# A change to a kernel

A Trainium2 kernel in Tile for eight cores. Each change is traced through the code before it is run; then its result is given, and at the end why.

## The inputs

From the reference program:

~~~python
D_MODEL = 1024
BATCH = 1
SEQ = 512
DEPTH = 2
GRID_W = 64
CTX_LEN = 256
EPS = 1e-6
N_MOD = 6
ATTN_HEADS = 8
ATTN_KV_HEADS = 2
HEAD_DIM = 64
AXIS_DIM = HEAD_DIM // 2
ROPE_THETA = 10000.0
Q_BLOCK = 128
SSM_HEADS = 8
SSM_HEAD_DIM = 64
SSM_D_INNER = SSM_HEADS * SSM_HEAD_DIM
SSM_GROUPS = 2
SSM_STATE = 64
SSM_CONV_W = 3
SSM_CHUNK = 128
SSM_CONV_DIM = SSM_D_INNER + 2 * SSM_GROUPS * SSM_STATE
Q_DIM = ATTN_HEADS * HEAD_DIM
KV_DIM = ATTN_KV_HEADS * HEAD_DIM
IDX_K = Q_DIM
IDX_V = IDX_K + KV_DIM
IDX_Z = IDX_V + KV_DIM
IDX_XBC = IDX_Z + SSM_D_INNER
IDX_DT = IDX_XBC + SSM_CONV_DIM
IN_PROJ_DIM = IDX_DT + 2 * SSM_HEADS
MIX_OUT_DIM = Q_DIM + SSM_D_INNER
SC_CONV_W = 3
FFN_HIDDEN = -(-(8 * D_MODEL) // (3 * 256)) * 256
N_EVEN = (DEPTH + 1) // 2
N_ODD = DEPTH // 2
kernel_name = "hybrid_gqa_ssd_shortconv_dit_block"
~~~

The reference program's inputs, by name, type and shape, before any split over the cores:

~~~text
x: bfloat16 [1, 512, 1024]
c: bfloat16 [1, 1024]
ctx: bfloat16 [1, 256, 1024]
c_ctx: bfloat16 [1024]
ada_w: bfloat16 [2, 1024, 6144]
ada_b: bfloat16 [2, 6144]
norm_mix: bfloat16 [2, 1024]
norm_ffn: bfloat16 [2, 1024]
ffn_w_gate: bfloat16 [2, 1024, 2816]
ffn_w_up: bfloat16 [2, 1024, 2816]
ffn_w_down: bfloat16 [2, 2816, 1024]
hy_w_in: bfloat16 [1, 1024, 2064]
hy_q_norm: bfloat16 [1, 64]
hy_k_norm: bfloat16 [1, 64]
hy_conv_w: bfloat16 [1, 3, 768]
hy_conv_b: bfloat16 [1, 768]
hy_dt_bias: bfloat16 [1, 2, 8]
hy_a_log: bfloat16 [1, 2, 8]
hy_d_skip: bfloat16 [1, 8]
hy_ssm_norm: bfloat16 [1, 512]
hy_w_out: bfloat16 [1, 1024, 1024]
sc_w_in: bfloat16 [1, 1024, 3072]
sc_conv_w: bfloat16 [1, 3, 1024]
sc_w_out: bfloat16 [1, 1024, 1024]
final_norm: bfloat16 [1024]
~~~

## The kernel

This version passes the check below. Parts that the changes do not touch are left out, as marked.

~~~python
import numpy as np
import concourse.bass as bass
from concourse import mybir
BF = mybir.dt.bfloat16
F32 = mybir.dt.float32
AF = mybir.ActivationFunctionType
OP = mybir.AluOpType
AX = mybir.AxisListType
NWARM = 12
G8 = [list(range(8))]
EPS = 1e-6
ALL = ("core_a", "core_b", "hbm")
SHARE = {
    "YOA": "wo", "YOB": "sco", "H2A": "H", "wgu1": "wa2", "wd1": "wa1", "scw": "W", "H3A": "H1A", "H3B": "H1B",
    "part0A": "pT", "slots0A": "wa0", "part0B": "rope", "slots0B": "sel",
    "part1A": "pT", "slots1A": "wa0", "part1B": "rope", "slots1B": "sel",
    "sgA": "rq", "sgB": "vds", "gbs": "qc1", "usA": "qg", "usB": "WG", "yoA": "qc2", "yoB": "rs", "MB": "tmp0",
    "hidA": "qsq", "hidB": "bxT", "x3A": "x0A", "x3B": "x0B",
}
def input_shard_spec():
    return {
# ... lines 22 to 32 left out
def rope_tables():
    t = np.arange(512)
    row, col = (t // 64).astype(np.float32), (t % 64).astype(np.float32)
    inv = (1.0 / (10000.0 ** (np.arange(0, 32, 2, dtype=np.float32) / np.float32(32)))).astype(np.float32)
    ang = np.concatenate([row[:, None] * inv, col[:, None] * inv], -1).astype(np.float32)
    f = (np.arange(128) % 64) // 2
    return np.concatenate([np.cos(ang).T[f], np.sin(ang).T[f]], 1).astype(np.float32)
def constants():
    i = np.arange(128)
    upper = (i[:, None] <= i[None, :]).astype(np.float32)
# ... lines 43 to 56 stand in the diff
    rot = np.zeros((128, 128), np.float32)
    e = np.arange(0, 128, 2)
    rot[e + 1, e] = -1.0
    rot[e, e + 1] = 1.0
    up = i[:, None] <= i[None, :]
    lo = i[:, None] >= i[None, :]
    masks = [np.where(m, 0.0, -1e30).astype(np.float32) for m in (up, lo)]
    return np.concatenate([np.eye(128, dtype=np.float32), blk, rot] + masks, 1)
class InOrder:
    def __init__(self, tc, engine):
        self.tc, self.engine, self.strict = tc, engine, True
    def __getattr__(self, name):
        method = getattr(self.engine, name)
        def call(*args, **kwargs):
            ins = method(*args, **kwargs)
            return self.tc.keep_in_program_order(ins) if self.strict else ins
        return call
def kernel(tc, ins, outs):
    nc = tc.nc
    P = nc.gpsimd
    PE, V, S = InOrder(tc, nc.tensor), InOrder(tc, nc.vector), InOrder(tc, nc.scalar)
    PE.strict = False
    out = outs[0]
    np_bf = mybir.dt.np(BF)
    cst_d = nc.inline_tensor(np.ascontiguousarray(constants()), name="cst_table")
    sel_d = nc.inline_tensor(np.ascontiguousarray(row_selectors().astype(np_bf)), name="sel_table")
    rope_d = nc.inline_tensor(np.ascontiguousarray(rope_tables()), name="rope_table")
    csb_d = nc.inline_tensor(np.ascontiguousarray(small_constants().astype(np_bf)), name="csb_table")
    oh_d = nc.inline_tensor(np.eye(8, dtype=np.float32), name="onehot_table")
# ... lines 86 to 89 left out
    ):
        def T(shape, dt, name):
            return sb.tile(shape, dt, name=SHARE.get(name, name))
        def bank():
            return psa.tile([128, 512], F32, name="bank")
        def bankb():
            return psa.tile([128, 1024], BF, name="bank")
        def bank2():
            return psb.tile([128, 1024], F32, name="bank2")
        def table(name):
            S.preload_act_table_set(name)
        def warm(ps, n):
            for _ in range(n):
                tc.keep_in_program_order(PE.matmul(ps, onesb[:], warmb[:], start=True, stop=True))
        LOGEXP, SILU = "natural_log_exp_and_others", "silu_and_others"
        dma, dma2 = InOrder(tc, nc.sync).dma_start, S.dma_start
        def after(load, ins):
            tc.add_manual_dep(
                load.ins,
                ins.ins.name,
                mybir.DependencyInfo(mybir.DependencyClass.Sync, mybir.DependencyReason.DATA),
                reason="bulk load behind an exchange",
            )
        def gather(pieces, kind="repeat"):
            outs_ = [p[1] for p in pieces]
            with tc.collective(replica_groups=G8, shared_outs=outs_, sems=len(pieces)) as cc:
                for (make, o, i, pat), sem in zip(pieces, cc.sems):
                    if make is not None:
                        make()
                    inc = cc.remote_dma_broadcast_einops(o, i, remote_sem=sem, **{kind: pat})
                    cc.wait_inc(sem, inc, acquire=[o])
                return cc.last_trigger
        table(LOGEXP)
        wa0 = T([128, 2048], BF, "wa0")
        dma(out=wa0[:], in_=ins["ada_w"][0, :, 0:2048])
        cc2 = T([128, 2], BF, "cc2")
        dma2(out=cc2[:, 0:1], in_=ins["c"].rearrange("a p -> p a"))
        dma2(out=cc2[:, 1:2], in_=ins["c_ctx"].rearrange("(p a) -> p a", a=1))
        csbt = T([128, 640], BF, "csbt")
        dma2(out=csbt[:], in_=csb_d[:])
        xr = T([96, 1024], BF, "xr")
        dma(out=xr[64:96], in_=ins["ctx"][0])
        pid = nc.sync.partition_id()
        grp = pid // 4
        dma(out=xr[0:32], in_=ins["x"][0, bass.ds(pid * 32, 32), :])
        dma(out=xr[32:64], in_=ins["x"][0, bass.ds(pid * 32 + 256, 32), :])
        vec1 = T([128, 128], BF, "vec1")
        dma2(out=vec1[0:96], in_=ins["ada_b"].rearrange("l (r p) -> (l r) p", p=128))
        dma2(out=vec1[96:112], in_=ins["norm_mix"].rearrange("l (r p) -> (l r) p", p=128))
        dma2(out=vec1[112:128], in_=ins["norm_ffn"].rearrange("l (r p) -> (l r) p", p=128))
        wv = ins["hy_w_in"][0].rearrange("(k p) n -> p k n", p=128)
        W = T([128, 8, 450], BF, "W")
        dma(out=W[:, :, 0:64], in_=wv[:, :, bass.ds(pid * 64, 64)])
        dma(out=W[:, :, 64:128], in_=wv[:, :, bass.ds(grp * 64 + 512, 64)])
        dma(out=W[:, :, 128:192], in_=wv[:, :, bass.ds(grp * 64 + 640, 64)])
        vec2 = T([40, 128], BF, "vec2")
        V.memset(vec2[:], 1.0)
        cw = ins["hy_conv_w"][0]
        cb = ins["hy_conv_b"]
        dma(out=vec2[8:11, 0:64], in_=cw[:, bass.ds(grp * 64 + 512, 64)])
        dma(out=vec2[8:11, 64:128], in_=cw[:, bass.ds(pid * 64, 64)])
        dma(out=vec2[11:12, 0:64], in_=cb[:, bass.ds(grp * 64 + 512, 64)])
        dma(out=vec2[11:12, 64:128], in_=cb[:, bass.ds(pid * 64, 64)])
        dma(out=vec2[12:15, 0:64], in_=cw[:, bass.ds(grp * 64 + 640, 64)])
        dma(out=vec2[15:16, 0:64], in_=cb[:, bass.ds(grp * 64 + 640, 64)])
        dma(out=vec2[15:16, 64:128], in_=cb[:, bass.ds(grp * 64 + 640, 64)])
        dma(out=vec2[16:19], in_=ins["sc_conv_w"][0][:, bass.ds(pid * 128, 128)])
        P.dma_start(out=vec2[0:8], in_=ins["final_norm"].rearrange("(r p) -> r p", p=128))
        P.dma_start(out=vec2[19:20, 0:64], in_=ins["hy_q_norm"][:, :])
        P.dma_start(out=vec2[19:20, 64:128], in_=ins["hy_k_norm"][:, :])
        P.dma_start(out=vec2[32:40, 64:128], in_=ins["hy_ssm_norm"][0].rearrange("(r p) -> r p", p=64))
        bs = T([128, 8], BF, "bs")
        P.dma_start(out=bs[:, 0:2], in_=ins["hy_dt_bias"][0].rearrange("a b -> (a b)").partition_broadcast(128))
        P.dma_start(out=bs[:, 2:4], in_=ins["hy_a_log"][0].rearrange("a b -> (a b)").partition_broadcast(128))
        P.dma_start(out=bs[:, 4:5], in_=ins["hy_d_skip"][0].partition_broadcast(128))
        wdt = T([128, 8, 2, 8], BF, "wdt")
        w_first = dma(out=wdt[:].rearrange("p k d h -> p k (d h)"), in_=wv[:, :, 2048:2064])
        oh = T([128, 8], F32, "oh")
        dma(out=oh[:], in_=oh_d[bass.ds(pid, 1), :].rearrange("a b -> (a b)").partition_broadcast(128))
        dma(out=W[:, :, 194:258], in_=wv[:, :, bass.ds(grp * 64 + 1792, 64)])
        dma(out=W[:, :, 258:322], in_=wv[:, :, bass.ds(pid * 64 + 1280, 64)])
        dma(out=W[:, :, 322:386], in_=wv[:, :, bass.ds(grp * 64 + 1920, 64)])
        dma(out=W[:, :, 386:450], in_=wv[:, :, bass.ds(pid * 64 + 768, 64)])
        eyeb, blk, rotm, nfb, nbb = (csbt[:, i * 128 : i * 128 + 128] for i in range(5))
# ... lines 174 to 181 left out
        def rsqrt(dst, src, n):
            S.activation(dst, src, AF.Ln, bias=epst[0 : dst.shape[0]], scale=1.0 / n)
            S.activation(dst, dst, AF.Exp, scale=-0.5)
        ce = T([128, 2], F32, "ce")
        S.activation(ce[:], cc2[:], AF.Exp, scale=-1.0)
        V.tensor_scalar_add(ce[:], ce[:], 1.0)
# ... lines 188 to 193 stand in the diff
        rsx = T([96, 1], F32, "rsx")
        rsqrt(rsx[:], ssx[:], 1024)
        dfull = T([96, 96], F32, "dfull")
        V.tensor_scalar(dfull[:], eyeb[0:96, 0:96], rsx[:], None, OP.mult)
# ... lines 198 to 208 stand in the diff
        xnv = xn[:].rearrange("p (k t) -> p k t", k=8)
        for k in range(8):
            for h in range(2):
                PE.matmul(xnv[:, k, 0:96], xr[:, k * 128 : k * 128 + 128], dhl[:, h, :], start=(h == 0), stop=(h == 1))
        vT = T([128, 128], F32, "vT")
        tp = bankb()
        PE.transpose(tp[:, 0:128], vec1[:], eyeb)
# ... lines 216 to 222 left out
        V.tensor_reduce(mo[:].rearrange("p m k w -> p (m k w)"), MA[:].rearrange("p r f -> p f r"), AX.X, OP.add)
        S1 = T([128, 8, 2], F32, "S1")
        B1 = T([128, 8, 2], F32, "B1")
        V.tensor_tensor(S1[:], mo[:, 1], b1[:].unsqueeze(2).to_broadcast([128, 8, 2]), OP.add)
        V.tensor_tensor(S1[:], S1[:], nmix[:, 0, :].unsqueeze(2).to_broadcast([128, 8, 2]), OP.mult)
        V.tensor_tensor(B1[:], mo[:, 0], adab[:, 0, 0, :].unsqueeze(2).to_broadcast([128, 8, 2]), OP.add)
        ho = T([128, 8, 96], BF, "ho")
        H = T([128, 8, 8, 96], BF, "H")
        tmp0 = T([128, 8, 96], F32, "tmp0")
        def make_h0(k0, k1):
            def f():
                for w, a, b in ((0, 0, 64), (1, 64, 96)):
                    n = [128, k1 - k0, b - a]
                    V.tensor_tensor(tmp0[:, k0:k1, a:b], xnv[:, k0:k1, a:b], S1[:, k0:k1, w : w + 1].to_broadcast(n), OP.mult)
                    V.tensor_tensor(ho[:, k0:k1, a:b], tmp0[:, k0:k1, a:b], B1[:, k0:k1, w : w + 1].to_broadcast(n), OP.add)
            return f
        trig0 = gather([(make_h0(2 * j, 2 * j + 2), H[:, :, 2 * j : 2 * j + 2, :], ho[:, 2 * j : 2 * j + 2, :], "R p k f -> S p R k f") for j in range(4)])
        rope = T([128, 1024], F32, "rope")
# ... lines 241 to 247 stand in the diff
        for j in range(2):
            dma(out=wa1[:, j * 2048 : j * 2048 + 2048], in_=ins["ada_w"][0, :, 2048 + j * 2048 : 4096 + j * 2048])
        for j in range(3):
# ... lines 251 to 269 stand in the diff
        rcos, rsin = rope[:, 0:512], rope[:, 512:1024]
        xps = bank()
        xpv = xps[:].rearrange("p (k h t) -> p k h t", k=8, h=2)
        for k in range(8):
            PE.matmul(xps[:, k * 64 : k * 64 + 64], xr[0:64, k * 128 : k * 128 + 128], eyeb[0:64, 0:64], start=True, stop=True)
        x0 = [T([128, 8, 32], F32, "x0" + "AB"[h]) for h in range(2)]
        for h in range(2):
            S.copy(x0[h][:], xpv[:, :, h])
        v2 = T([128, 40], F32, "v2")
        tp = bankb()
        PE.transpose(tp[:, 0:40], vec2[:], eyeb[0:40, 0:40])
# ... lines 281 to 288 stand in the diff
        V.tensor_reduce(wds[:], wdm[:], AX.X, OP.add)
        V.tensor_copy(W[:, :, 192:194], wds[:])
        def diags(name, np_, col, dup=1):
            t = T([np_, 3, dup, np_], BF, name)
            for j in range(3):
                for w in range(dup):
                    V.tensor_scalar(t[:, j, w, :], eyeb[0:np_, 0:np_], v2[0:np_, col + j : col + j + 1], None, OP.mult)
            return t[:].rearrange("p j w n -> p j (w n)")
        dgl = diags("dgl", 128, 8)
        dgz = diags("dgz", 64, 12, 2)
        dgs = diags("dgs", 128, 16)
        na = T([128, 2], F32, "na")
        S.activation(na[:], bs[:, 2:4], AF.Exp)
        dsk = T([128, 1], F32, "dsk")
# ... lines 303 to 309 stand in the diff
            P.memset(t[:, n - 1 : n], 0.0)
        qT = T([65, 512], BF, "qT")
        kT = T([65, 768], BF, "kT")
        P.memset(kT[64:65, :], 1.0)
# ... lines 314 to 398 stand in the diff
        PE.matmul(cv[:, 2, :], onesf[:], da[:, :, 0], start=True, stop=True)
        PE.matmul(cv[:, 3, :], onesf[:], da[:, :, 1], start=True, stop=True)
        for i in range(5):
# ... lines 402 to 408 stand in the diff
        pk = T([128, 16], F32, "pk")
        V.tensor_copy(pk[:, 0:8].rearrange("p (d t) -> p d t", d=2), acol[:, 0:2, 0:4])
        V.tensor_scalar(pk[:, 8:16].rearrange("p (d t) -> p d t", d=2), adj[:, :, 0:4], -1.0, None, OP.mult)
        p48 = T([128, 3, 16], BF, "p48")
        for j in range(2):
            V.tensor_copy(p48[:, j, :], pk[:])
# ... lines 415 to 474 stand in the diff
        stv = ssb[:, 0:320].rearrange("p (t n) -> p t n", t=5)
        gp = ssb[:, 512:1024]
        pT = T([128, 6, 512], BF, "pT")
        def keys(j):
            sp_ = bank()
            PE.matmul(sp_[:], kT[:, j * 128 : j * 128 + 128], qT[:], start=True, stop=True)
            S.activation(pT[:, j, :], sp_[:], AF.Exp)
        def values(j):
            PE.matmul(op_, vb[:, j, :], pT[:, j, :], start=(j == 0), stop=(j == 5))
# ... lines 484 to 486 left out
        P.tensor_tensor(Wm[:], E[:, 0, :], E[:, 1, :], OP.add)
        xw = T([128, 6, 2, 64], BF, "xw")
        for d in range(2):
            V.tensor_tensor(xw[:, :, d, :], bxT[:, :, 64:128], wS[:, d, :].unsqueeze(2).to_broadcast([128, 6, 64]), OP.mult)
        for c in range(4):
            PE.matmul(gp[:, c * 128 : c * 128 + 128], xbl[0:64, c * 128 : c * 128 + 128], C2[0:64, c * 128 : c * 128 + 128], start=True, stop=True)
# ... lines 493 to 502 left out
        for j in range(1, 5):
            V.scalar_tensor_tensor(Hs[:, j, :], Hs[:, j - 1, :], cd2[:, j : j + 1], stv[:, j, :], OP.mult, OP.add)
            P.tensor_copy(Hb[64:128, 4 - j, :], Hs[64:128, j, :])
            if j == 1:
                V.tensor_tensor(Cs[:], C2[:], ER[:], OP.mult)
            if j == 2:
                V.tensor_tensor(WG[:], gp, Wm[:], OP.mult)
# ... lines 510 to 515 stand in the diff
        keys(5)
        yp = bank()
        for c in range(4):
            cc_ = slice(c * 128, c * 128 + 128)
            PE.matmul(yp[64:128, cc_], bxT[:, c, 64:128], WG[:, cc_], start=True, stop=False)
            PE.matmul(yp[64:128, cc_], Hb[:, c, :], Cs[:, cc_], start=False, stop=True)
        values(4)
        values(5)
        mix = T([128, 8, 2, 32], BF, "mix")
        mixv = mix[:].rearrange("p s h i -> p h s i")
        v4 = lambda t: t.rearrange("p (h s i) -> p h s i", h=2, s=8)
        ysk = T([128, 512], F32, "ysk")
        V.scalar_tensor_tensor(ysk[64:128], xbl[64:128], dsk[64:128], yp[64:128], OP.mult, OP.add)
        V.tensor_tensor(mixv[64:128], v4(ysk[64:128]), v4(zs[64:128]), OP.mult)
        rs = T([64, 512], F32, "rs")
        S.activation(rs[:], op_[64:128], AF.Ln)
        S.activation(rs[:], rs[:], AF.Exp, scale=-1.0)
        V.tensor_tensor(mixv[0:64], v4(op_[0:64]), v4(rs[:]), OP.mult)
        Mv = T([128, 80], F32, "Mv")
        V.tensor_reduce(Mv[:], MB[:].rearrange("p r f -> p f r"), AX.X, OP.add)
        V.tensor_tensor(Mv[:], Mv[:], vT[:, 16:96], OP.add)
        M0 = Mv[:, 0:32].rearrange("p (m k) -> p m k", m=4)
        M1 = Mv[:, 32:80].rearrange("p (m k) -> p m k", m=6)
        def scale_vec(name, sc, nrm):
            t = T([128, 8], F32, name)
            V.scalar_tensor_tensor(t[:], sc, 1.0, nrm, OP.add, OP.mult)
# ... lines 542 to 547 left out
        mixs = mix[:].rearrange("p s h i -> p s (h i)")
        trig1 = gather(
            [
                (None, mxy[64:128], mixs[64:128], "R p S f -> S p R f"),
                (None, mx[0:64], mixs[0:64], "R p S f -> S p R f"),
# ... lines 553 to 560 stand in the diff
        V.tensor_tensor(mxg[64:128], mxy[64:128], v2[64:128, 32:40].unsqueeze(2).to_broadcast([64, 8, 64]), OP.mult)
        gs = bank()
        sqv = sqm[:].rearrange("p (g h) t -> p h g t", g=2)
        gsv = gs[64:128, 0:128].rearrange("p (g t) -> p g t", g=2)
# ... lines 565 to 567 left out
        rsqrt(gr[64:128], gsv, 256)
        for g in range(2):
            V.tensor_tensor(mx[64:128, g * 4 : g * 4 + 4], mxg[64:128, g * 4 : g * 4 + 4], gr[64:128, g : g + 1, :].to_broadcast([64, 4, 64]), OP.mult)
        bk = lambda a: a.unsqueeze(2).to_broadcast([128, 8, 32])
        def proj_res(wt, act, gate, res, name):
            ps = bank()
            for kf in range(8):
                for r in range(8):
                    PE.matmul(ps[:, kf * 64 : kf * 64 + 64], wt[:, r, kf * 128 : kf * 128 + 128], act[:, r, :], start=(r == 0), stop=(r == 7))
            pv = ps[:].rearrange("p (k h t) -> p k h t", k=8, h=2)
            xo = [T([128, 8, 32], F32, name + "AB"[h]) for h in range(2)]
            for h in range(2):
                V.tensor_tensor(xo[h][:], pv[:, :, h], bk(gate), OP.mult)
                V.tensor_tensor(xo[h][:], xo[h][:], res[h][:], OP.add)
            return xo
        def norm_gather(xo, A, B, h, name, sp):
            xa = T([128, 8, 32], F32, "xa" + "AB"[h])
            P.tensor_tensor(xa[:], xo[:], bk(A), OP.mult)
            sq_ = T([128, 8, 32], BF, "sq" + "AB"[h])
            S.activation(sq_[:], xo[:], AF.Square)
            for k in range(8):
                PE.matmul(sp, onesb[:], sq_[:, k, :], start=(k == 0), stop=(k == 7))
            rt = T([128, 32], F32, "rn" + "AB"[h])
            rsqrt(rt[:], sp, 1024)
            r = rt[:].unsqueeze(1).to_broadcast([128, 8, 32])
            hsb = T([128, 8, 32], BF, "hsb" + "AB"[h])
            Hn = T([128, 8, 8, 32], BF, name + "AB"[h])
            def mk(k0, k1):
# ... lines 596 to 602 left out
        def ffn_up(l, Hn, h, hooks={}):
# ... lines 604 to 618 left out
            table(LOGEXP)
            return hid
        def ffn_down(l, hid, h):
            part = T([128, 2, 8, 4, 32], BF, f"part{l}" + "AB"[h])
            slots = T([128, 2, 8, 128], BF, f"slots{l}" + "AB"[h])
            def mk(j):
                def f():
                    ps = bank2()
                    for kk in range(4):
                        kf = 4 * j + kk
                        for i, (a, b_) in enumerate(sz):
                            m = b_ - a
                            PE.matmul(ps[:, kk * 256 : kk * 256 + 256], wd[l][0:m, i, kf * 128 : kf * 128 + 128], hid[0:m, i, :], start=(i == 0), stop=(i == 2))
                    for q, eng in ((0, S.copy), (1, V.tensor_copy)):
                        src = ps[:].rearrange("p (k s f) -> p s k f", k=4, s=8)
                        eng(part[:, j, 4 * q : 4 * q + 4], src[:, 4 * q : 4 * q + 4])
                return f
            t = gather([(mk(j), slots[:, j], part[:, j].rearrange("p s k f -> p s (k f)"), "R p S f -> S p R f") for j in range(2)], kind="rearrange")
            return slots, t
        def ffn_sum(slots, gate, res, h, name, ps):
            xo = T([128, 8, 32], F32, name + "AB"[h])
            for j in range(2):
                for r in range(8):
                    PE.matmul(ps[:, j * 128 : j * 128 + 128], eyeb, slots[:, j, r, :], start=(r == 0), stop=(r == 7))
            for j in range(2):
                jj = slice(4 * j, 4 * j + 4)
                V.tensor_tensor(xo[:, jj], ps[:, j * 128 : j * 128 + 128].rearrange("p (k f) -> p k f", k=4), bk(gate)[:, jj], OP.mult)
                V.tensor_tensor(xo[:, jj], xo[:, jj], res[:, jj], OP.add)
            return xo
        def ffn_pipeline(l, HA, HB, gate, res, finish):
            got = {}
# ... lines 650 to 656 stand in the diff
            def finish_a():
                got["h"] = finish(got["x"], 0, got["ps"][:, 256:512])
            hidB = ffn_up(l, HB, 1, {5: sum_a, 7: finish_a} if l == 0 else {})
            sB, _ = ffn_down(l, hidB, 1)
# ... lines 661 to 663 left out
            def finish_b():
                ps = bank()
                x = ffn_sum(sB, gate, res[1], 1, "x2" if l == 0 else "x4", ps)
                return x, finish(x, 1, ps[:, 256:512])
            return got["x"], got["h"], finish_b
        x1 = proj_res(wo, mx, M0[:, 0, :], x0, "x1")
        HA, _ = norm_gather(x1[0], A0f, M0[:, 1, :], 0, "H1", bank()[:, 0:32])
        HB, trig2 = norm_gather(x1[1], A0f, M0[:, 1, :], 1, "H1", bank()[:, 0:32])
        scw = T([128, 8, 3, 128], BF, "scw")
        scv = ins["sc_w_in"][0].rearrange("(k p) (m n) -> p k m n", p=128, m=3)
        for m in range(3):
            l_ = dma(out=scw[:, :, m, :], in_=scv[:, :, m, bass.ds(pid * 128, 128)])
# ... lines 676 to 682 stand in the diff
            ps = bank2()
            reg = {2: ps[:, 0:256], 1: ps[:, 256:512], 0: ps[:, 512:768]}
            for k in range(8):
                for m in (2, 1, 0):
                    PE.matmul(reg[m], scw[:, k, m, :], Hn[:, :, k, :], start=(k == 0 and m != 1), stop=(k == 7), skip_group_check=True)
            us = T([128, 256], F32, "us" + "AB"[h])
            S.copy(us[:], reg[2])
# ... lines 690 to 696 stand in the diff
        yb = T([128, 8, 2, 32], BF, "yb")
        V.tensor_tensor(yb[:].rearrange("p s h i -> p h s i"), v4(gbs[:]), v4(cp[:]), OP.mult)
        my = T([128, 8, 64], BF, "my")
        gather([(None, my[:], yb[:].rearrange("p s h i -> p s (h i)"), "R p S f -> S p R f")], kind="rearrange")
        x3 = proj_res(sco, my, M1[:, 2, :], [x2A, x2B], "x3")
        HA, _ = norm_gather(x3[0], A1f, M1[:, 3, :], 0, "H3", bank()[:, 0:32])
        HB, _ = norm_gather(x3[1], A1f, M1[:, 3, :], 1, "H3", bank()[:, 0:32])
        def final(x4, h, sp):
            xfb = T([128, 8, 32], BF, "hsb" + "AB"[h])
            V.tensor_tensor(xfb[:], x4[:], bk(fnorm), OP.mult)
            sq_ = T([128, 8, 32], BF, "sq" + "AB"[h])
            S.activation(sq_[:], x4[:], AF.Square)
            for k in range(8):
                PE.matmul(sp[0:32, 0:1], sq_[:, k, :], onesb[:, 0:1], start=(k == 0), stop=(k == 7))
            tpo = psb.tile([128, 2048], BF, name="bank2")
            for k in range(8):
                PE.transpose(tpo[0:32, k * 128 : k * 128 + 128], xfb[:, k, :], eyeb)
            r4 = T([32, 1], F32, "r4" + "AB"[h])
            rsqrt(r4[:], sp[0:32, 0:1], 1024)
            yo = T([32, 1024], BF, "yo" + "AB"[h])
            YO = T([32, 8, 1024], BF, "YO" + "AB"[h])
            def mk(q):
                def f():
                    o, i = yo[:, q * 512 : q * 512 + 512], tpo[0:32, q * 512 : q * 512 + 512]
                    if q == 0:
                        S.activation(o, i, AF.Copy, scale=r4[:])
                    else:
                        V.tensor_scalar(o, i, r4[:], None, OP.mult)
                return f
            gather([(mk(q), YO[:, :, q * 512 : q * 512 + 512], yo[:, q * 512 : q * 512 + 512], "R p f -> S p R f") for q in range(2)])
            ov = out[0, h * 256 : h * 256 + 256].rearrange("(r p) d -> p r d", p=32)
            for q in range(2):
                dma(out=ov[:, :, q * 512 : q * 512 + 512], in_=YO[:, :, q * 512 : q * 512 + 512])
        _, _, finish_b = ffn_pipeline(1, HA, HB, M1[:, 5, :], x3, final)
        finish_b()
~~~

## The check

Each version is built for the chip and then run in the instruction-level simulator with its race detector on. The run must end, and the outputs must be finite and agree with the reference within bounds. A version can fail by a data race, a semaphore race, a deadlock, NaN or inf, wrong values, a read of memory that it has not written, or a refusal by the build. The simulator fills memory that was never written with NaN and refuses most reads of bytes that still belong to an earlier tile. Tile gives a tile its slot at its first write; tiles of one tag take their slots in the order in which the code first writes them, while other ready work may be reordered; a deadlock over slots is found when the kernel is built.

## Change 1, to the kernel above

~~~diff
--- before.py
+++ after.py
@@ -43,14 +43,15 @@
     lower = (i[:, None] >= i[None, :]).astype(np.float32)
     return np.concatenate([upper, lower], 1)
 def row_selectors():
-    sel = np.zeros((48, 20, 128), np.float32)
+    sel = np.zeros((48, 15, 128), np.float32)
     for p in range(3):
-        for c in range(16):
-            sel[p * 16 + c, c, :] = 1.0
         for c in range(4):
-            sel[p * 16 + c, 16 + c, 0:64] = 1.0
-            sel[p * 16 + 4 + c, 16 + c, 64:128] = 1.0
-    return sel.reshape(48, 2560)
+            f, b = p * 16 + c, p * 16 + 4 + c
+            sel[f, 0, :] = sel[b, 1, :] = 1.0
+            sel[f, 2, 0:64] = sel[b, 2, 64:128] = 1.0
+            sel[p * 16 + 8 + c, 3 + c, :] = sel[p * 16 + 12 + c, 7 + c, :] = 1.0
+            sel[f, 11 + c, :] = sel[b, 11 + c, :] = 1.0
+    return sel.reshape(48, 1920)
 def small_constants():
     i = np.arange(128)
     blk = (i[:, None] // 64 == i[None, :] // 64).astype(np.float32)
@@ -188,6 +189,11 @@
         V.reciprocal(ce[:], ce[:])
         cs = T([128, 2], BF, "cs")
         V.tensor_tensor(cs[:], cc2[:], ce[:], OP.mult)
+        pa = bank()
+        for j in range(16):
+            PE.matmul(pa[:, 2 * j : 2 * j + 2], wa0[:, j * 128 : j * 128 + 128], cs[:], start=True, stop=True)
+        ma = T([128, 32], F32, "ma")
+        V.tensor_copy(ma[:], pa[:, 0:32])
         junk = T([96, 1024], BF, "junk")
         ssx = T([96, 1], F32, "ssx")
         S.activation(junk[:], xr[:], AF.Square, accum_out=ssx[:])
@@ -198,11 +204,6 @@
         dhl = T([96, 2, 96], BF, "dhl")
         V.tensor_copy(dhl[:, 0, :], dfull[:])
         V.tensor_tensor(dhl[:, 1, :], dfull[:], dhl[:, 0, :], OP.subtract)
-        pa = bank()
-        for j in range(16):
-            PE.matmul(pa[:, 2 * j : 2 * j + 2], wa0[:, j * 128 : j * 128 + 128], cs[:], start=True, stop=True)
-        ma = T([128, 32], F32, "ma")
-        V.tensor_copy(ma[:], pa[:, 0:32])
         MA = T([128, 8, 32], F32, "MA")
         after(w_first, gather([(None, MA[:], ma[:], "R p f -> S p R f")]))
         xn = bank2()
@@ -241,7 +242,7 @@
         after(dma(out=rope[:], in_=rope_d[:]), trig0)
         cstt = T([128, 256], F32, "cstt")
         dma(out=cstt[:], in_=cst_d[:])
-        sel = T([48, 20, 128], BF, "sel")
+        sel = T([48, 15, 128], BF, "sel")
         dma(out=sel[:].rearrange("p r n -> p (r n)"), in_=sel_d[:])
         wa1 = T([128, 4096], BF, "wa1")
         wa2 = T([128, 6144], BF, "wa2")
@@ -251,19 +252,16 @@
             dma(out=wa2[:, j * 2048 : j * 2048 + 2048], in_=ins["ada_w"][1, :, j * 2048 : j * 2048 + 2048])
         wo = T([128, 8, 1024], BF, "wo")
         wgu, wd = [], []
-        def load_ffn(l):
+        def load_up(l):
             wgu.append(T([128, 2, 8, 352], BF, f"wgu{l}"))
-            wd.append(T([128, 3, 1024], BF, f"wd{l}"))
             first = dma(out=wgu[l][:, 0], in_=ins["ffn_w_gate"][l].rearrange("(k p) n -> p k n", p=128))
             dma(out=wgu[l][:, 1], in_=ins["ffn_w_up"][l].rearrange("(k p) n -> p k n", p=128))
-            if l == 0:
-                load_down(l)
             return first
         def load_down(l):
+            wd.append(T([128, 3, 1024], BF, f"wd{l}"))
             first = dma(out=wd[l][:, 0:2, :], in_=ins["ffn_w_down"][l, 0:256].rearrange("(k p) n -> p k n", p=128))
             dma(out=wd[l][0:96, 2, :], in_=ins["ffn_w_down"][l, 256:352])
             return first
-        load_ffn(0)
         dma(out=wo[0:64], in_=ins["hy_w_out"][0, 0:512].rearrange("(r p) n -> p r n", p=64))
         dma(out=wo[64:128], in_=ins["hy_w_out"][0, 512:1024].rearrange("(r p) n -> p r n", p=64))
         upf, lof = cstt[:, 0:128], cstt[:, 128:256]
@@ -281,8 +279,6 @@
         V.tensor_copy(v2[:], tp[:, 0:40])
         fnorm = v2[:, 0:8]
         V.tensor_scalar(v2[0:64, 19:20], v2[0:64, 19:20], 0.125, None, OP.mult)
-        eye = T([128, 128], F32, "eye")
-        P.tensor_copy(eye[:], eyeb)
         wdm = T([128, 8, 2, 8], F32, "wdm")
         V.tensor_tensor(wdm[:], wdt[:], oh[:].unsqueeze(1).unsqueeze(1).to_broadcast([128, 8, 2, 8]), OP.mult)
         wds = T([128, 8, 2], F32, "wds")
@@ -303,7 +299,7 @@
         V.tensor_copy(dsk[:], bs[:, 4:5])
         pl = T([128, 514], BF, "pl")
         pc = T([128, 258], BF, "pc")
-        pz = T([64, 514], BF, "pz")
+        pz = T([128, 514], BF, "pz")
         gu = T([128, 514], BF, "gu")
         for t, n in ((pl, 514), (pc, 258), (pz, 514), (gu, 514)):
             P.memset(t[:, 0:1], 0.0)
@@ -314,85 +310,92 @@
         vb = T([128, 6, 128], BF, "vb")
         P.memset(vb[:, :, 64:128], 1.0)
         PE.strict = True
-        vdp, bxl, qkp, czp = bank(), bank(), bank(), bank()
-        cx = bank2()
-        qkc, vdc, bxc = cx[:, 0:256], cx[0:66, 256:512], cx[:, 512:768]
+        qkp, vtp, bxl, czp = bank(), bank(), bank(), bank()
+        nq, cx = bank2(), bank2()
+        qkc, bxc = cx[:, 0:256], cx[:, 512:768]
+        vtv = vtp[:, 0:396].rearrange("p (t n) -> p t n", t=6)
+        lat = lambda k: H[:, :, k, 0:64].rearrange("p r (h i) -> p h r i", h=2)
+        ctx_ = lambda k: H[:, :, k, 64:96]
+        def in_qk(k):
+            PE.matmul(qkp[:], W[:, k, 0:128], lat(k), start=(k == 0), stop=(k == 7))
+            PE.matmul(qkc, W[:, k, 0:128], ctx_(k), start=(k == 0), stop=(k == 7))
+        def in_v(k):
+            for i in range(6):
+                r, a = (i % 2) * 4, (i // 2) * 32
+                PE.matmul(vtv[:, i, :], H[:, r : r + 4, k, a : a + 32], W[:, k, 128:194], start=(k == 0 and i == 0), stop=(k == 7), skip_group_check=True)
+        def in_bx(k):
+            PE.matmul(bxl[:], W[:, k, 194:322], lat(k), start=(k == 0), stop=(k == 7))
+            PE.matmul(bxc, W[:, k, 194:322], ctx_(k), start=(k == 0), stop=(k == 7))
+        def in_cz(k):
+            PE.matmul(czp[:], W[:, k, 322:450], lat(k), start=(k == 0), stop=(k == 7))
         warm(qkp[:], NWARM)
-        for k in range(8):
-            st, sp = k == 0, k == 7
-            lat, ctx_ = H[:, :, k, 0:64].rearrange("p r (h i) -> p h r i", h=2), H[:, :, k, 64:96]
-            PE.matmul(qkp[:], W[:, k, 0:128], lat, start=st, stop=sp)
-            PE.matmul(qkc, W[:, k, 0:128], ctx_, start=st, stop=sp, skip_group_check=True)
-            PE.matmul(vdp[0:66], W[:, k, 128:194], lat, start=st, stop=sp)
-            PE.matmul(vdc, W[:, k, 128:194], ctx_, start=False, stop=sp, skip_group_check=True)
-            PE.matmul(bxl[:], W[:, k, 194:322], lat, start=st, stop=sp)
-            PE.matmul(bxc, W[:, k, 194:322], ctx_, start=st, stop=sp)
-            PE.matmul(czp[:], W[:, k, 322:450], lat, start=st, stop=sp)
+        for k in range(2):
+            in_qk(k)
+            in_v(k)
+            in_bx(k)
+            in_cz(k)
+        for k in range(2, 8):
+            in_qk(k)
+        for k in range(2, 8):
+            in_v(k)
         qsq = T([128, 768], BF, "qsq")
         S.activation(qsq[:, 0:512], qkp[:], AF.Square)
         S.activation(qsq[:, 512:768], qkc, AF.Square)
-        vds = T([66, 768], F32, "vds")
-        V.tensor_copy(vds[:, 0:512], vdp[0:66])
-        V.tensor_copy(vds[:, 512:768], vdc)
-        nq = bank2()
+        gq = v2[:, 19:20]
+        qg = T([128, 768], BF, "qg")
+        V.tensor_scalar(qg[:, 0:512], qkp[:], gq, None, OP.mult)
+        V.tensor_scalar(qg[64:128, 512:768], qkc[64:128], gq[64:128], None, OP.mult)
+        qc1 = T([128, 512], F32, "qc1")
+        P.tensor_tensor(qc1[:], qg[:, 0:512], rcos, OP.mult)
         PE.matmul(nq[:, 0:512], blk, qsq[:, 0:512], start=True, stop=True)
         PE.matmul(nq[:, 512:768], blk, qsq[:, 512:768], start=True, stop=True)
-        rq = T([128, 768], F32, "rq")
-        rsqrt(rq[:], nq[:, 0:768], 64)
-        V.tensor_copy(pl[:, 1:513], bxl[:])
-        vtp = bank()
-        vtv = vtp[:, 0:396].rearrange("p (t n) -> p t n", t=6)
-        for i in range(6):
-            PE.transpose(vtv[:, i, :], vds[:, i * 128 : i * 128 + 128], eye[0:66, 0:66])
-        V.tensor_copy(pz[:, 1:513], czp[0:64])
+        rot = bank()
+        PE.matmul(rot[:], rotm, qg[:, 0:512], start=True, stop=True)
         dtr = T([128, 6, 2], F32, "dtr")
         V.tensor_tensor(dtr[:], vtv[:, :, 64:66], bs[:, 0:2].unsqueeze(1).to_broadcast([128, 6, 2]), OP.add)
         dta = T([128, 6, 2], F32, "dta")
         V.scalar_tensor_tensor(dta[:], dtr[:], -1.0, dtr[:], OP.mult, OP.max)
-        V.tensor_copy(pc[:, 1:257], bxc)
+        V.tensor_copy(vb[:, :, 0:64], vtv[:, :, 0:64])
+        rq = T([128, 768], F32, "rq")
+        rsqrt(rq[:], nq[:, 0:768], 64)
         S.activation(dta[:], dta[:], AF.Exp, scale=-1.0)
         S.activation(dta[:], dta[:], AF.Ln, bias=onesf[:, 0:1])
+        qc2 = T([128, 512], F32, "qc2")
+        V.tensor_tensor(qc2[:], rot[:], rsin, OP.mult)
+        V.tensor_tensor(qc2[:], qc2[:], qc1[:], OP.add)
+        V.tensor_tensor(kT[0:64, 0:512], qc2[64:128], rq[64:128, 0:512], OP.mult)
+        P.tensor_tensor(kT[0:64, 512:768], qg[64:128, 512:768], rq[64:128, 512:768], OP.mult)
+        V.tensor_tensor(qT[0:64, :], qc2[0:64], rq[0:64, 0:512], OP.mult)
+        nm = T([128, 4], F32, "nm")
+        def rowmax(i):
+            sp_ = bank2()
+            PE.matmul(sp_[:, 0:512], qT[0:64, i * 128 : i * 128 + 128], kT[0:64, 0:512], start=True, stop=True)
+            PE.matmul(sp_[:, 512:768], qT[0:64, i * 128 : i * 128 + 128], kT[0:64, 512:768], start=True, stop=True)
+            V.tensor_reduce(nm[:, i : i + 1], sp_[:, 0:768], AX.X, OP.max, negate=True)
+        for k in range(2, 8):
+            in_cz(k)
+        S.copy(pz[:, 1:513], czp[:])
+        for k in range(2, 6):
+            in_bx(k)
         dt = T([128, 6, 2], F32, "dt")
         lnd = T([128, 6, 2], F32, "lnd")
         da = T([128, 6, 2], F32, "da")
-        gq = v2[:, 19:20]
-        qg = T([128, 512], BF, "qg")
-        V.scalar_tensor_tensor(qg[:], qkp[:], gq, rq[:, 0:512], OP.mult, OP.mult)
         V.scalar_tensor_tensor(dt[:], dtr[:], 0.0, dta[:], OP.max, OP.add)
         V.tensor_scalar(lnd[:], dt[:], 1e-18, None, OP.max)
         S.activation(lnd[:], lnd[:], AF.Ln)
+        table(SILU)
         V.scalar_tensor_tensor(da[:], dt[:], -1.0, na[:].unsqueeze(1).to_broadcast([128, 6, 2]), OP.mult, OP.mult)
-        V.scalar_tensor_tensor(kT[0:64, 512:768], qkc[64:128], gq[64:128], rq[64:128, 512:768], OP.mult, OP.mult)
-        yl = bank()
-        def conv(dg, src, ps, n, **kw):
-            for j in range(3):
-                PE.matmul(ps, dg[:, j, :], src[:, j : j + n], start=(j == 0), stop=(j == 2), **kw)
-        conv(dgl, pl, yl[:], 512)
-        rot = bank()
-        PE.matmul(rot[:], rotm, qg[:], start=True, stop=True)
-        qc1 = T([128, 512], F32, "qc1")
-        P.tensor_tensor(qc1[:], qg[:], rcos, OP.mult)
-        qc2 = T([128, 512], F32, "qc2")
-        V.tensor_tensor(qc2[:], rot[:], rsin, OP.mult)
-        V.tensor_tensor(qT[0:64, :], qc1[0:64], qc2[0:64], OP.add)
-        P.tensor_tensor(kT[0:64, 0:512], qc1[64:128], qc2[64:128], OP.add)
-        yzc = bank2()
-        yz, yc = yzc[:, 0:512], yzc[:, 512:768]
-        conv(dgz, pz, yz, 512)
-        conv(dgl, pc, yc, 256)
-        S.copy(vb[:, :, 0:64], vtv[:, :, 0:64])
+        rowmax(0)
+        for k in range(6, 8):
+            in_bx(k)
         zs = T([128, 512], F32, "zs")
-        xbl = T([128, 512], BF, "xbl")
-        xbc = T([128, 256], BF, "xbc")
-        C2 = T([128, 512], BF, "C2")
-        table(SILU)
-        S.activation(zs[64:128], czp[64:128], AF.Silu)
-        S.activation(xbl[:], yl[:], AF.Silu, bias=v2[:, 11:12])
-        S.activation(xbc[:], yc, AF.Silu, bias=v2[:, 11:12])
-        S.activation(C2[:], yz, AF.Silu, bias=v2[:, 15:16])
-        table(LOGEXP)
-        cv = vtp[:, 400:424].rearrange("p (a t) -> p a t", a=4)
-        cv2 = vtp[:, 424:429]
+        S.activation(zs[64:128], pz[64:128, 1:513], AF.Silu)
+        S.copy(pl[:, 1:513], bxl[:])
+        S.copy(pc[:, 1:257], bxc)
+        cvt = bank()
+        yc = cvt[:, 0:256]
+        cv = cvt[:, 400:424].rearrange("p (a t) -> p a t", a=4)
+        cv2 = cvt[:, 424:429]
         FCH, BCH = (4, 5, 0, 1, 2), (5, 4, 3, 2, 1)
         PE.matmul(cv[:, 0, :], upf, da[:, :, 0], start=True, stop=True)
         PE.matmul(cv[:, 1, :], lof, da[:, :, 1], start=True, stop=True)
@@ -402,7 +405,7 @@
             PE.matmul(cv2[0:64, i : i + 1], onesf[:, 0:64], da[:, FCH[i], 0:1], start=True, stop=True)
             PE.matmul(cv2[64:128, i : i + 1], onesf[:, 0:64], da[:, BCH[i], 1:2], start=True, stop=True)
         ac = T([128, 29], F32, "ac")
-        V.tensor_copy(ac[:], vtp[:, 400:429])
+        V.tensor_copy(ac[:], cvt[:, 400:429])
         acol = ac[:, 0:24].rearrange("p (a t) -> p a t", a=4)
         adj = T([128, 2, 6], F32, "adj")
         V.tensor_tensor(adj[:], acol[:, 0:2, :], lnd[:].rearrange("p t d -> p d t"), OP.subtract)
@@ -415,60 +418,58 @@
             V.tensor_tensor(pk[:] if j == 0 else p48[:, 2, :], pk[:], p48[:, j, :], OP.subtract)
         wS = T([128, 2, 6], F32, "wS")
         V.tensor_tensor(wS[:], acol[:, 2:4, :], adj[:], OP.subtract)
+        rowmax(1)
+        def conv(dg, src, ps, n, **kw):
+            for j in range(3):
+                PE.matmul(ps, dg[:, j, :], src[:, j : j + n], start=(j == 0), stop=(j == 2), **kw)
+        yl = bank()
+        conv(dgl, pl, yl[:], 512)
+        conv(dgl, pc, yc, 256)
+        yz = bank()
+        conv(dgz, pz[0:64], yz[:], 512)
+        t48 = bankb()
+        PE.transpose(t48[0:48, 0:128], p48[:].rearrange("p a b -> p (a b)"), eyeb)
+        r48 = T([48, 128], BF, "r48")
+        V.tensor_copy(r48[:], t48[0:48, 0:128])
+        rA = T([48, 4, 128], BF, "rA")
+        V.tensor_tensor(rA[:], r48[:].unsqueeze(1).to_broadcast([48, 4, 128]), sel[:, 11:15, :], OP.mult)
+        xbl = T([128, 512], BF, "xbl")
+        xbc = T([128, 256], BF, "xbc")
+        C2 = T([128, 512], BF, "C2")
+        S.activation(xbl[:], yl[:], AF.Silu, bias=v2[:, 11:12])
+        S.activation(xbc[:], yc, AF.Silu, bias=v2[:, 11:12])
+        S.activation(C2[:], yz[:], AF.Silu, bias=v2[:, 15:16])
+        table(LOGEXP)
+        rowmax(2)
+        E = T([128, 2, 512], BF, "E")
         S.activation(wS[:], wS[:], AF.Exp)
         cd2 = T([128, 5], F32, "cd2")
         S.activation(cd2[:], ac[:, 24:29], AF.Exp)
-        pb_ = bank()
-        def ada(j0, j1):
-            for j in range(j0, j1):
-                wt = wa1[:, j * 128 : j * 128 + 128] if j < 32 else wa2[:, (j - 32) * 128 : (j - 31) * 128]
-                PE.matmul(pb_[:, j : j + 1], wt, cs[:, 0:1], start=True, stop=True)
-        ada(0, 32)
-        nm = T([128, 4], F32, "nm")
-        def rowmax(i):
-            sp_ = bank2()
-            PE.matmul(sp_[:, 0:512], qT[0:64, i * 128 : i * 128 + 128], kT[0:64, 0:512], start=True, stop=True)
-            PE.matmul(sp_[:, 512:768], qT[0:64, i * 128 : i * 128 + 128], kT[0:64, 512:768], start=True, stop=True)
-            V.tensor_reduce(nm[:, i : i + 1], sp_[:, 0:768], AX.X, OP.max, negate=True)
-        rowmax(0)
-        rowmax(1)
-        t48 = bankb()
-        PE.transpose(t48[0:48, 0:128], p48[:].rearrange("p a b -> p (a b)"), eyeb)
-        ada(32, 80)
-        r48 = T([48, 128], BF, "r48")
-        V.tensor_copy(r48[:], t48[0:48, 0:128])
-        rowmax(2)
+        def decay(d, mk):
+            D = bank()
+            PE.matmul(D[:], eyeb, mk.unsqueeze(1).to_broadcast([128, 4, 128]), start=True, stop=False)
+            PE.matmul(D[:], sel[:, d, :], rA[:].rearrange("p c n -> p (c n)"), start=False, stop=False)
+            PE.matmul(D[:], r48[:], sel[:, 3 + 4 * d : 7 + 4 * d, :].rearrange("p c n -> p (c n)"), start=False, stop=True)
+            S.activation(E[:, d, :], D[:], AF.Exp)
         rowmax(3)
-        E = T([128, 2, 512], BF, "E")
-        for d, mk in ((0, nfb), (1, nbb)):
-            D = bank()
-            for c in range(4):
-                o = D[:, c * 128 : c * 128 + 128]
-                PE.matmul(o, sel[:, d * 4 + c, :], r48[:], start=True, stop=False)
-                PE.matmul(o, r48[:], sel[:, 8 + d * 4 + c, :], start=False, stop=False)
-                PE.matmul(o, eyeb, mk, start=False, stop=True)
-            S.activation(E[:, d, :], D[:], AF.Exp)
-        mb = T([128, 80], F32, "mb")
-        S.copy(mb[:], pb_[:, 0:80])
+        nmb = T([128, 4], BF, "nmb")
+        V.tensor_copy(nmb[:], nm[:])
+        decay(0, nfb)
+        decay(1, nbb)
         R = bank()
-        for c in range(4):
-            PE.matmul(R[:, c * 128 : c * 128 + 128], sel[:, 16 + c, :], r48[:], start=True, stop=True)
+        PE.matmul(R[:], sel[:, 2, :], rA[:].rearrange("p c n -> p (c n)"), start=True, stop=True)
         ER = T([128, 512], BF, "ER")
         S.activation(ER[:], R[:], AF.Exp)
+        tpm = psb.tile([128, 2048], BF, name="bank2")
+        for i in range(4):
+            PE.transpose(tpm[0:1, i * 128 : i * 128 + 128], nmb[:, i : i + 1], eyeb)
+        V.tensor_copy(qT[64:65, :], tpm[0:1, 0:512])
         tpb = bankb()
         for i in range(6):
             src = xbl[:, i * 128 : i * 128 + 128] if i < 4 else xbc[:, (i - 4) * 128 : (i - 3) * 128]
             PE.transpose(tpb[:, i * 128 : i * 128 + 128], src, eyeb)
-        nmb = T([128, 4], BF, "nmb")
-        V.tensor_copy(nmb[:], nm[:])
-        tpm = bankb()
-        for i in range(4):
-            PE.transpose(tpm[0:1, i * 128 : i * 128 + 128], nmb[:, i : i + 1], eyeb)
-        V.tensor_copy(qT[64:65, :], tpm[0:1, 0:512])
         bxT = T([128, 6, 128], BF, "bxT")
         V.tensor_copy(bxT[:], tpb[:, 0:768].rearrange("p (t n) -> p t n", t=6))
-        MB = T([128, 8, 80], F32, "MB")
-        gather([(None, MB[:], mb[:], "R p f -> S p R f")])
         opb = bank2()
         op_ = opb[:, 0:512]
         ssb = bank2()
@@ -510,6 +511,14 @@
         V.tensor_copy(Hb[0:64], Hs[0:64, 1:5, :])
         values(1)
         keys(3)
+        pb_ = bank()
+        for j in range(80):
+            wt = wa1[:, j * 128 : j * 128 + 128] if j < 32 else wa2[:, (j - 32) * 128 : (j - 31) * 128]
+            PE.matmul(pb_[:, j : j + 1], wt, cs[:, 0:1], start=True, stop=True)
+        mb = T([128, 80], F32, "mb")
+        S.copy(mb[:], pb_[:, 0:80])
+        MB = T([128, 8, 80], F32, "MB")
+        gather([(None, MB[:], mb[:], "R p f -> S p R f")])
         values(2)
         keys(4)
         values(3)
@@ -553,8 +562,8 @@
             ],
             kind="rearrange",
         )
-        sco = T([128, 8, 1024], BF, "sco")
-        after(dma(out=sco[:], in_=ins["sc_w_out"][0].rearrange("(k p) n -> p k n", p=128)), trig1)
+        after(load_up(0), trig1)
+        load_down(0)
         sqm = T([128, 8, 64], BF, "sqm")
         S.activation(sqm[64:128], mxy[64:128], AF.Square)
         mxg = T([128, 8, 64], F32, "mxg")
@@ -650,7 +659,7 @@
             hidA = ffn_up(l, HA, 0)
             sA, trig = ffn_down(l, hidA, 0)
             if l == 0:
-                after(load_down(1), trig)
+                after(load_up(1), trig)
             def sum_a():
                 got["ps"] = bank()
                 got["x"] = ffn_sum(sA, gate, res[0], 0, "x2" if l == 0 else "x4", got["ps"])
@@ -676,7 +685,7 @@
             if m == 0:
                 after(l_, trig2)
         fin0 = lambda x, h, ps: norm_gather(x, A1m, M1[:, 0, :], h, "H2", ps[:, 0:32])
-        load_ffn(1)
+        load_down(1)
         x2A, (H2A, trig3), finish_b = ffn_pipeline(0, HA, HB, M0[:, 3, :], x1, fin0)
         gbs = T([128, 512], F32, "gbs")
         def sc_in(Hn, h):
@@ -690,7 +699,9 @@
             V.tensor_tensor(gu[:, 1 + h * 256 : 257 + h * 256], reg[1], us[:], OP.mult)
             S.copy(gbs[:, h * 256 : h * 256 + 256], reg[0])
         sc_in(H2A, 0)
-        x2B, (H2B, _) = finish_b()
+        x2B, (H2B, trigh) = finish_b()
+        sco = T([128, 8, 1024], BF, "sco")
+        after(dma(out=sco[:], in_=ins["sc_w_out"][0].rearrange("(k p) n -> p k n", p=128)), trigh)
         sc_in(H2B, 1)
         cp = bank()
         conv(dgs, gu, cp[:], 512)
~~~

### Trace

1. The hunks in order.
   - `row_selectors`: 20 rows become 15, 1920 columns.
   - `pa`/`ma`: moved ahead of the norm of `xr`.
   - `sel` tile: `[48, 15, 128]`.
   - `load_ffn`: split into `load_up` and `load_down`; the early `load_ffn(0)` is removed.
   - `eye` is removed, and `pz` has 128 partitions.
   - Input projection: rewritten in four functions. `vdp` and `vds` go; `vtp` is filled by matmul. Norm, rotation, convolutions, cumulative sums, row maxima and decay are reordered.
   - `ada` and the MB gather move into the attention loop.
   - The `load_up(0)` DMA follows `trig1`, `load_up(1)` follows `trig`, and `sco` follows `trigh`.

2. Do the new selectors match the rows of `r48`? Row p*16+c is forward `acol`, +4 backward, +8 forward `-adj`, +12 backward.
   - `rA` multiplies `r48` by `sel[:, 11:15, :]`, which is one on rows f and b of chunk c only.
   - For d=0, block c=0, `sel[:, 0, :]` sums rows 0, 16 and 32 of `rA`, which is forward chunk 0. For d=1, c=3, rows 7, 23 and 39 survive.
   - The third matmul takes `sel[:, 3 + 4 * d : 7 + 4 * d, :]`: d=0 gives 3..6 (rows 8+c), d=1 gives 7..10 (rows 12+c).
   - `R` uses index 2: f on columns 0:64, b on 64:128, as before.
   
   The highest index is 14 of 15. The 0/1 product is exact in bf16, so the sums equal the old ones.

3. Does putting the mask first harm `D`? The three matmuls cover all 512 columns, and only the mask matmul has start. Masked entries stay near -1e30 and Exp gives 0; the others add to 0. The broadcast is a moving operand of 4 × 128 = 512 elements, which is one bank.

4. Is `vtv` in the right layout with valid bits? `in_v` uses `H[:, r : r + 4, k, a : a + 32]` as stationary (128 columns) and 66 columns of `W` as moving.
   - i=0: r=0, a=0, tokens 0..127. i=3: r=4, a=32, tokens 384..511, matching `p h r i`. i=5: r=4, a=64, context 128..255.
   - Six regions of 66 make 396 of 512 floats.
   - Start is set only at k=0, i=0. The Trainium skill's PSUM page says that first_mm clears the whole bank on the quadrants written, and that later groups on disjoint columns then overwrite. So i=1..5 at k=0 overwrite, and k=1..7 add. No other start touches this bank before `dtr` and `vb` read it.

5. Do the split groups of `bxl`, `bxc`, `czp` survive the interruption after k=1? Each has its own bank: `bxc` is `cx[:, 512:768]`, the second bank of `cx`, and `qkc` is the first. `in_cz` resumes 2..7, and `in_bx` 2..5 then 6..7. The tiles stay live, so `rot` and `rowmax(0)` cannot take their slots.

6. Can the slots deadlock with `PE.strict`? The pool lines are left out; eight banks suggest four `bank` and two `bank2`.
   - `bank`: qkp, vtp, bxl, czp fill four. `rot` is the fifth. `qkp` is last read by Square on S and by `V.tensor_scalar(qg[:, 0:512], qkp[:], ...)`, both ahead of `rot` and waiting on nothing behind it.
   - `bank2`: `cx`, then `nq`. `rowmax(0)` comes before `in_bx(6)`, so `cx` is still live; it must get `nq`'s slot. `nq` is read by the Ln in `rsqrt(rq...)`, which is before it. Slots come from a free pool, so a rotation onto `cx` is not required.
   - `rowmax(1)`: the reduction of `rowmax(0)` frees a slot.
   - `cvt`, `yl`, `yz`, `t48`: `czp` goes with `S.copy(pz...)`, `bxl` with `S.copy(pl...)`, `vtp` with the `vb` copy, `rot` with `qc2`. The first `D` can take `t48` after `r48`.
   - `tpm`, `opb`, `ssb`: `ssb` needs `tpm` or a row maximum released, and the copy into `qT[64:65, :]` precedes.
   
   No holder's release lies behind its claimant on an in-order engine.

7. Does `yc` collide with `cv` in `cvt`? `cv` sits at 400:424, `cv2` at 424:429, `yc` at 0:256. The `ac` copy reads the former before `conv(dgl, pc, yc, 256)` issues, and same-bank accesses of two engines are serialised. The conv's start clears bits but not data, and `cv` is finished.

8. Does deferring `rq` change the mathematics? `blk` sums over 64 partitions, so `rq` is constant within a head per token and commutes with `rotm`. `gq` is applied before the rotation, as earlier. `qT` takes `qc2[0:64]*rq[0:64]`, `kT` takes the upper half with the upper `rq`. `qg[0:64, 512:768]` is never written; its readers take `[:, 0:512]` and `[64:128, 512:768]` only. The two P operations read SBUF operands, so P touches no PSUM.

9. Are `pz` and `zs` sound? `S.copy(pz[:, 1:513], czp[:])` precedes the Silu from `pz[64:128, 1:513]`; the edge memsets cover 128 partitions. `conv(dgz, pz[0:64], ...)` contracts 64 rows with 128 columns of `dgz`. Rounding z to bf16 is mild. `lnd`'s Ln precedes `table(SILU)`, and `table(LOGEXP)` precedes `wS`, `cd2` and the decay Exps.

10. Are the loads present before use? `wgu` is appended 0 then 1, `wd` 0 then 1. `load_up(0)` and `load_down(0)` are traced before the pipelines. `load_up(1)` runs within pipeline 0, before pipeline 1. `wd1` shares `wa1` and `wgu1` shares `wa2`; their last readers are the 80 `pb_` matmuls, now in the attention loop but still earlier. `sco` is written after `trigh`, before `proj_res(sco, ...)`, and `YOB` follows it. `finish_b()` returns the pair of `norm_gather`, so `trigh` is a trigger. Each later load on the sync queue waits on an earlier exchange, and none of those exchanges needs a load placed behind it.

11. Does the moved MB exchange close? `mb` is copied after 80 matmuls, `MB` takes `tmp0`'s slot, and `Mv` reduces it after the loop. `pb_` is freed by `S.copy(mb...)`, so `yp` and the keys find slots.

12. Space and names: `sel`'s tag shrinks from 5120 to 4096 (its sharer `slots0B` needs 4096), `eye` drops 512, `qg` gains 512 and `rA` adds 1024. The net is zero, with `vds`'s tag no larger than before. `vds` survives as a tag for `sgB` only. Whether a left-out line names `eye` cannot be seen. The only printed use was in the removed transposes.

13. Weighing: no fault was found. The riskiest access is `rowmax(0)` taking a `bank2` slot while `cx` is still accumulating; it is closed by `rsqrt(rq[:], nq[:, 0:768], 64)`, which frees `nq` first. Next come the shared-bank groups in `vtv`, closed by `start=(k == 0 and i == 0)`. The forecast is a pass, with residual doubt over unseen pool lines.

Verdict before the run: it passes the check (chance of passing: 85 in 100).

### Result

The version was refused by the build.

~~~text
AssertionError: matmul: the stationary operand (lhsT) lowers to [[6144, 128], [768, 4], [1, 32]], which must be a [K, M] pattern with exactly one free dimension (got 3 dims including the partition dim); slice or rearrange lhsT so its free dims merge (the compiler back end: "RHS AP can only have one free dimension")
~~~

## Trying a fix

The message refuses a matmul whose stationary operand lowers to `[[6144, 128], [768, 4], [1, 32]]`. `H` is `[128, 8, 8, 96]`: its row is 8 * 8 * 96 = 6144 elements, one `r` step is 8 * 96 = 768, and 32 tokens follow at step 1. That is `H[:, r : r + 4, k, a : a + 32]` in `in_v`, added by the change. Since 768 is not 32, the two free dimensions cannot merge. `lat(k)` has as many dimensions but is always the moving operand; the other printed stationary operands keep one free dimension.

A repair can supply stationary operands of one source core each, without changing token order. Four 32-column matmuls, written to output quadrants 32q, do so. Relaying `H` would alter its exchange and tag; a staging copy would need space. The start flag must reach every quadrant once, at k=0, i=0.

~~~diff
--- before.py
+++ after.py
@@ -323,5 +323,6 @@
             for i in range(6):
                 r, a = (i % 2) * 4, (i // 2) * 32
-                PE.matmul(vtv[:, i, :], H[:, r : r + 4, k, a : a + 32], W[:, k, 128:194], start=(k == 0 and i == 0), stop=(k == 7), skip_group_check=True)
+                for q in range(4):
+                    PE.matmul(vtv[q * 32 : q * 32 + 32, i, :], H[:, r + q, k, a : a + 32], W[:, k, 128:194], start=(k == 0 and i == 0), stop=(k == 7), skip_group_check=True)
         def in_bx(k):
             PE.matmul(bxl[:], W[:, k, 194:322], lat(k), start=(k == 0), stop=(k == 7))
~~~

Each stationary operand becomes `[[6144, 128], [1, 32]]`, and quadrant q receives the tokens of core r+q, so the 128-token order holds. By the Trainium skill's PSUM page a start clears one bank only on the quadrants written, so the four starts leave each other's bits alone. No space is added. The risks are output starts at 32 and 96, which no printed matmul uses, and a later fault hidden by this build refusal. A pass is likelier than not. Chance of passing: 77 in 100.

The patched version passed the check.

The run confirms the operand cure: the rest of the version passed too, though the patched version was not run on a chip. Output starts at 32 and 96 were accepted. The patch gives up 128-column weights: 48 matmuls become 192. The start flag per quadrant was not tested alone. One correction: "has as many dimensions" is false, since `lat(k)` has three free dimensions and the refused operand two. No other place needs mending.

## Why change 1 failed

The rule comes from the message: a stationary operand must have exactly one free dimension after lowering. All six values of i give `in_v` the same shape, so its first matmul is already illegal.

Before the change the same tokens were only the moving operand (`lat`, `ctx_`), where several free dimensions are accepted. The stationary one was `W[:, k, 128:194]`, a single contiguous run. The change swapped the roles.

On a chip. The build refuses this version, so no program exists and nothing reaches a chip.

The trace in hindsight. Step 4 went wrong. It quoted the operand as "stationary (128 columns)" and checked token order, bank size and written bits, but assumed that any slice adding up to 128 columns may be loaded as weights. It never worked out the steps, which the shape of `H` gives. The removed line `PE.matmul(vdp[0:66], W[:, k, 128:194], lat, start=st, stop=sp)` had kept the strided view on the moving side, so the exchange of operands was visible in the diff.

Step 3 counted a moving operand's elements and step 4 the stationary operand's columns, but no step asked how many free dimensions the stationary one has. The token order of step 4 carries over to the patched version, where each group of 32 tokens lands in its own quadrant. The trace named no fault at all.

To carry over. When a change swaps a matmul's operands, write out the new lhsT as step and count pairs from the tile's shape and check that its free dims merge into one; a strided view accepted as the moving operand may be refused as the stationary one.
